# A change to a kernel

A Trainium2 kernel in Tile. Each change is traced through the code before it is run; then its result is given, and at the end why.

## The inputs

From the reference program:

~~~python
D_MODEL = 1024
BATCH = 1
SEQ = 1024
DEPTH = 1
PLE_DIM = 256
LRU_WIDTH = D_MODEL
LRU_BLOCKS = 8
LRU_BLOCK = LRU_WIDTH // LRU_BLOCKS
CONV_WIDTH = 4
LRU_C = 8.0
GLA_HEADS = 4
GLA_DK = D_MODEL // 2 // GLA_HEADS
GLA_DV = D_MODEL // GLA_HEADS
GLA_GATE_RANK = 16
GLA_TAU = 16.0
GLA_CHUNK = 64
PEER_HEADS = 8
PEER_KEYS = 128
PEER_EXPERTS = PEER_KEYS * PEER_KEYS
PEER_TOPK = 16
PEER_QDIM = 128
PEER_HALF = PEER_QDIM // 2
PEER_TOKEN_BLOCK = 128
DN_ALPHA = (2.0 * DEPTH) ** 0.25
DN_BETA = (8.0 * DEPTH) ** -0.25
LN_EPS = 1e-5
RMS_EPS = 1e-6
IN_SPLITS = (LRU_WIDTH, LRU_WIDTH, GLA_HEADS * GLA_DK, GLA_HEADS * GLA_DK,
             GLA_HEADS * GLA_DV, GLA_HEADS * GLA_DV, GLA_GATE_RANK, D_MODEL, D_MODEL)
IN_WIDTH = sum(IN_SPLITS)
kernel_name = "hawk_gla_peer_deepnorm_hybrid"
_first_inputs = setup_inputs
~~~

The reference program's inputs, by name, type and shape:

~~~text
x: float32 [1, 1024, 1024]
p: float32 [1, 1, 1024, 256]
w_in: float32 [1, 1024, 7184]
conv_w: float32 [1, 4, 1024]
conv_b: float32 [1, 1024]
lru_wr: float32 [1, 8, 128, 128]
lru_br: float32 [1, 8, 128]
lru_wi: float32 [1, 8, 128, 128]
lru_bi: float32 [1, 8, 128]
lru_lambda: float32 [1, 1024]
gla_wf2: float32 [1, 16, 512]
gla_bf: float32 [1, 512]
gla_norm_g: float32 [1, 1024]
w_out: float32 [1, 1024, 1024]
ln1_g: float32 [1, 1024]
ln1_b: float32 [1, 1024]
peer_wq: float32 [1, 1024, 1024]
peer_subkeys: float32 [1, 8, 2, 128, 64]
peer_u: float32 [1, 16384, 1024]
peer_v: float32 [1, 16384, 1024]
ple_gate_w: float32 [1, 1024, 1024]
ple_proj_w: float32 [1, 256, 1024]
ln2_g: float32 [1, 1024]
ln2_b: float32 [1, 1024]
~~~

## The kernel

This version passes the check below. Parts that the changes do not touch are left out, as marked.

~~~python
from contextlib import ExitStack
import concourse.bass as bass
import concourse.tile as tile
from concourse import mybir
from concourse.masks import make_identity
from concourse._compat import with_exitstack
F32 = mybir.dt.float32
F32R = mybir.dt.float32r
BF16 = mybir.dt.bfloat16
I32 = mybir.dt.int32
U32 = mybir.dt.uint32
AF = mybir.ActivationFunctionType
ALU = mybir.AluOpType
AX = mybir.AxisListType
PSUM = bass.MemoryType.PSUM
P = 128
T = 1024
D = 1024
KD = D // P
HT = 512
UT = 256
NH = T // HT
TT = HT // P
HEADS = 8
TOPK = 16
NSEL = HEADS * TOPK
KEYS = 128
ALPHA = 2.0 ** 0.25
LN_EPS = 1e-5
RMS_EPS = 1e-6
NEG = -3.0e38
ROWS = 6
RING = 10
RATE = (0.75, 0.5, 0.65)
ORDER = "GABGAGAGBGAGBGBGG"
LEVELS = (1, 2, 4, 8, 16, 32, 64)
@with_exitstack
def kernel_body(ctx: ExitStack, tc: tile.TileContext, a: dict, out: bass.AP, tap=None):
    nc = tc.nc
    const = ctx.enter_context(tc.tile_pool(name="const", bufs=1))
    acts = ctx.enter_context(tc.tile_pool(name="acts", bufs=1))
    peer = ctx.enter_context(tc.tile_pool(name="peer", bufs=1))
    keep = ctx.enter_context(tc.tile_pool(name="keep", bufs=3))
    rt = ctx.enter_context(tc.tile_pool(name="rt", bufs=1))
    small = ctx.enter_context(tc.tile_pool(name="small", bufs=2))
    gath = ctx.enter_context(tc.tile_pool(name="gath", bufs=ROWS))
    ps_f = ctx.enter_context(tc.tile_pool(name="ps_f", bufs=1, space=PSUM))
    dram = ctx.enter_context(tc.tile_pool(name="dram", bufs=1, space=bass.MemoryType.DRAM))
    mctx = ctx.enter_context(ExitStack())
    lru = mctx.enter_context(tc.tile_pool(name="lru", bufs=2))
    gla = mctx.enter_context(tc.tile_pool(name="gla", bufs=1))
    wpool = mctx.enter_context(tc.tile_pool(name="wpool", bufs=2))
    mconst = mctx.enter_context(tc.tile_pool(name="mconst", bufs=1))
    psg = mctx.enter_context(tc.tile_pool(name="psg", bufs=1, space=PSUM))
    ps = mctx.enter_context(tc.tile_pool(name="ps", bufs=1, space=PSUM))
    x1_d = dram.tile([T // P, P, D], F32, name="x1_d")
    base_d = dram.tile([T // P, P, D], F32, name="base_d")
    g_d = dram.tile([KEYS // 8, P, HT // 16, 8, 16], F32, name="g_d")
    sc_d = dram.tile([T // P, P, HEADS, 2 * KEYS], F32, name="sc_d")
    def pz(name):
        return ps.tile([P, 512], F32, name=name, tag="pz", bufs=3)
    ident = const.tile([P, P], F32, name="ident")
    make_identity(nc, ident)
    ones = mconst.tile([P, 1], F32, name="ones")
    nc.vector.memset(ones, 1.0)
    zeros_bf = mconst.tile([P, P], BF16, name="zeros_bf")
    nc.vector.memset(zeros_bf, 0.0)
    def load(name, src, shape):
        t = mconst.tile(shape, F32, name=name)
        nc.sync.dma_start(t, src)
        return t
    conv_w = load("conv_w", a["conv_w"], [P, 8, 4])
    conv_b = load("conv_b", a["conv_b"], [P, 8])
# ... lines 74 to 78 left out
    wf2 = load("gla_wf2", a["gla_wf2"], [16, 512])
    wfl = load("w_flow", a["w_flow"], [P, KD, 16])
    subk = load("subkeys", a["subkeys"], [P, HEADS, KEYS])
    nc.vector.tensor_scalar(gla_g, gla_g, 0.5, None, op0=ALU.mult)
    def row_bcast(t, src):
        nc.sync.dma_start(t, bass.AP(tensor=src.tensor, offset=src.offset, ap=[[0, P], [1, D]]))
        return t
    iota128 = const.tile([P, P], F32, name="iota128")
    nc.gpsimd.iota(iota128, pattern=[[1, P]], base=0, channel_multiplier=0, allow_small_or_imprecise_dtypes=True)
    iota16 = const.tile([P, TOPK], F32, name="iota16")
    nc.gpsimd.iota(iota16, pattern=[[1, TOPK]], base=0, channel_multiplier=0, allow_small_or_imprecise_dtypes=True)
    jcol = mconst.tile([P, 1], I32, name="jcol")
    nc.gpsimd.iota(jcol, pattern=[[0, 1]], base=0, channel_multiplier=1)
    j32i = mconst.tile([P, 1], I32, name="j32i")
    nc.vector.tensor_single_scalar(j32i, jcol, 31, op=ALU.bitwise_and)
    irow = mconst.tile([P, 32], I32, name="irow")
    nc.gpsimd.iota(irow, pattern=[[1, 32]], base=0, channel_multiplier=0)
    lmask = mconst.tile([P, 6, 32], F32, name="lmask")
    jsh = mconst.tile([P, 1], I32, name="jsh")
    ish = mconst.tile([P, 32], I32, name="ish")
    jf = mconst.tile([P, 1], F32, name="jf")
    i_f = mconst.tile([P, 32], F32, name="i_f")
# ... lines 101 to 114 left out
    bmask = mconst.tile([P, 4], F32, name="bmask")
# ... lines 116 to 118 left out
    c4 = mconst.tile([P, 8], F32, name="c4")
    e0 = mconst.tile([P, 8], F32, name="e0")
    e1 = mconst.tile([P, 8], F32, name="e1")
    e2 = mconst.tile([P, 8], F32, name="e2")
    nc.scalar.activation(e0, lam, AF.Abs)
    nc.scalar.activation(e0, e0, AF.Exp, scale=-1.0)
# ... lines 125 to 129 left out
    for n in (15, 13, 11, 9, 7, 5, 3, 1):
        nc.vector.tensor_mul(e2, e2, e1)
        nc.vector.tensor_scalar(e2, e2, 1.0 / n, None, op0=ALU.add)
    nc.vector.scalar_tensor_tensor(e2, e2, 2.0, e0, op0=ALU.mult, op1=ALU.mult)
    nc.vector.tensor_scalar(c4, lam, -1.0, 0.0, op0=ALU.mult, op1=ALU.max)
    nc.vector.tensor_add(c4, c4, e2)
    nc.vector.tensor_scalar(c4, c4, 4.0, None, op0=ALU.mult)
    nz = mconst.tile([P, 8], F32, name="nz")
    nc.vector.tensor_scalar(nz, c4, -2.0, None, op0=ALU.mult)
    half = mconst.tile([P, 1], F32, name="half")
    nc.vector.memset(half, 0.5)
    minus1 = mconst.tile([P, 1], F32, name="minus1")
    nc.vector.memset(minus1, -1.0)
    ngla_bf = mconst.tile([P, 4], F32, name="ngla_bf")
    nc.vector.tensor_scalar(ngla_bf, gla_bf, -1.0, None, op0=ALU.mult)
    QS, KS = {}, {}
    for lv in (1, 2, 4, 8, 16):
        QS[lv] = mconst.tile([P, UT], F32, name=f"qs{lv}")
        nc.gpsimd.memset(QS[lv], 0.0)
        if lv > 1:
            KS[lv] = mconst.tile([P, UT], F32, name=f"ks{lv}")
            nc.gpsimd.memset(KS[lv], 0.0)
    eps_r = mconst.tile([P, 1], F32, name="eps_r")
    nc.vector.memset(eps_r, RMS_EPS)
    eps_l = const.tile([P, 1], F32, name="eps_l")
    nc.vector.memset(eps_l, LN_EPS)
    flow = {"it": None, "credit": 0.0, "rate": 0.0, "routing": False}
    def pump(t):
        if flow["it"] is None:
            return
        flow["credit"] += t * flow["rate"]
        while flow["credit"] > 0:
            try:
                flow["credit"] -= next(flow["it"])
            except StopIteration:
                flow["it"] = None
                return
    def split(h, l, src):
        nc.scalar.activation(h, src, AF.Copy)
        nc.vector.tensor_tensor(l, src, h, op=ALU.subtract)
    def mm3(o, wh, wl, xh, xl, first, last):
        nc.tensor.matmul(o, wh, xh, start=first, stop=False)
        nc.tensor.matmul(o, wh, xl, start=False, stop=False)
        nc.tensor.matmul(o, wl, xh, start=False, stop=last)
    def weights(src, name, shape):
        raw = wpool.tile(shape, F32, name=f"raw_{name}", tag="wraw")
        nc.sync.dma_start(raw, src)
        h = wpool.tile(shape, F32R, name=f"wh_{name}", tag="wh")
        l = wpool.tile(shape, F32R, name=f"wl_{name}", tag="wl")
        split(h, l, raw)
        return h, l
    def matT(src, X, name):
        wh, wl = weights(src, name, [P, KD, P])
        o = pz(f"p{name}")
        for k in range(KD):
            mm3(o, wh[:, k], wl[:, k], X[0][:, k], X[1][:, k], k == 0, k == KD - 1)
        pump(5.2)
        return o
    def rows(X):
        return [[x[:, k] for k in range(KD)] for x in X]
    def mat(src, X, name, kd, done):
        o = [pz(f"p{name}{c}").rearrange("p (c e) -> p c e", c=2) for c in range(TT // 2)]
        n = max(kd // 4, 1)
        kk = kd // n
        W = [weights(src[:, j * kk:(j + 1) * kk], name, [P, kk, 256]) for j in range(n)]
        for c in range(TT):
            ts = slice(c * P, (c + 1) * P)
            for k in range(kd):
                wh, wl = W[k // kk]
                mm3(o[c // 2][:, c % 2], X[0][k][:, ts], X[1][k][:, ts], wh[:, k % kk], wl[:, k % kk],
                    k == 0, k == kd - 1)
            done(c, o[c // 2][:, c % 2])
            pump(0.33 * kd)
    conv_tail = mconst.tile([P, 8, 3], F32, name="conv_tail")
    nc.vector.memset(conv_tail, 0.0)
    h_last = mconst.tile([P, 8], F32, name="h_last")
    nc.vector.memset(h_last, 0.0)
    S = []
    for h in range(4):
        s_t = mconst.tile([P, 256], F32, name=f"S{h}")
        nc.vector.memset(s_t, 0.0)
        S.append(s_t)
    def lru_block(hf, n, X, m):
        zx = lru.tile([P, 3 + HT], F32, name="zx")
# ... lines 214 to 216 left out
        ua = lru.tile([P, HT], F32, name="ua")
        nc.scalar.activation(ua, o, AF.Identity, bias=conv_b[:, n:n + 1], scale=conv_w[:, n, 3:4])
        if hf + 1 < NH:
            nc.vector.tensor_copy(conv_tail[:, n], zx[:, HT:HT + 3])
        wri = lru.tile([P, 2, P], F32, name="wri")
# ... lines 222 to 230 left out
        r = lru.tile([P, HT], F32, name="r")
        nc.scalar.activation(r, pr, AF.Sigmoid, bias=lru_br[:, n:n + 1])
        iu = lru.tile([P, HT], F32, name="iu")
        nc.scalar.activation(iu, pi, AF.Sigmoid, bias=lru_bi[:, n:n + 1])
        nc.vector.tensor_mul(iu, iu, ua)
        c0 = lru.tile([P, HT], F32, name="c0", tag="gy")
        nc.scalar.activation(c0, r, AF.Exp, scale=nz[:, n:n + 1])
        nc.scalar.activation(r, r, AF.Tanh, scale=c4[:, n:n + 1])
        nc.scalar.activation(c0, c0, AF.Identity, bias=half, scale=0.5)
        c = lru.tile([P, HT], F32, name="c")
# ... lines 241 to 245 left out
        nc.scalar.activation(c, c, AF.Identity, bias=minus1, scale=-2.0)
# ... lines 247 to 251 left out
        gy = lru.tile([P, HT], F32, name="gy")
# ... lines 253 to 256 left out
        tg = lru.tile([P, HT], F32, name="tg", tag="gy")
        nc.scalar.activation(tg, o, AF.Tanh, scale=0.5)
        nc.vector.scalar_tensor_tensor(m[:, n], tg, 1.0, iu, op0=ALU.add, op1=ALU.mult)
        yield
    def gla_flow(X):
        wh = gla.tile([P, KD, 16], F32R, name="wfh")
        wl = gla.tile([P, KD, 16], F32R, name="wfl_")
        split(wh, wl, wfl)
        o = pz("pfl")
        for k in range(KD):
            mm3(o[:16], wh[:, k], wl[:, k], X[0][:, k], X[1][:, k], k == 0, k == KD - 1)
        fl = gla.tile([16, HT], F32, name="fl")
        nc.scalar.activation(fl, o[:16], AF.Copy)
        return fl
    def gla_head(hf, h, X, fl, m):
        o = pz("pf")
        nc.tensor.matmul(o, wf2[:, h * P:(h + 1) * P], fl, start=True, stop=True)
        al = gla.tile([P, HT], F32, name="al")
        ab = gla.tile([P, HT], F32, name="ab")
        nc.scalar.activation(ab, o, AF.Abs, bias=gla_bf[:, h:h + 1])
        nc.scalar.activation(al, o, AF.Relu, bias=ngla_bf[:, h:h + 1], scale=-1.0)
        nc.scalar.activation(ab, ab, AF.Exp, scale=-1.0)
        nc.scalar.activation(ab, ab, AF.Ln, bias=1.0)
        nc.vector.tensor_add(al, al, ab)
        c0 = gla.tile([P, HT], F32, name="c0", tag="tr")
        nc.scalar.activation(c0, al, AF.Exp, scale=-1.0 / 16.0)
        nc.scalar.activation(al, al, AF.Tanh, scale=-1.0 / 32.0)
        nc.scalar.activation(c0, c0, AF.Identity, bias=half, scale=0.5)
        nc.vector.scalar_tensor_tensor(al, al, 1.0, c0, op0=ALU.subtract, op1=ALU.mult)
        nc.vector.scalar_tensor_tensor(al, al, 2.0, c0, op0=ALU.add, op1=ALU.mult)
        nc.scalar.activation(al, al, AF.Identity, bias=minus1, scale=2.0)
        o = matT(a["w_z"][16 + h], X, "zq")
        q_ = gla.tile([P, HT], F32, name="q_")
        nc.scalar.activation(q_, o, AF.Copy, scale=128.0 ** -0.5)
        o = matT(a["w_z"][20 + h], X, "zk")
        k_ = gla.tile([P, HT], F32, name="k_")
        nc.scalar.activation(k_, o, AF.Copy)
        v = gla.tile([P, TT, 256], F32, name="v")
        def v_done(c, o):
            nc.scalar.activation(v[:, c], o, AF.Copy)
        mat(a["w_v"][h], rows(X), "zv", KD, v_done)
        yield
        oT = gla.tile([P, 2, HT], F32, name="oT")
# ... lines 300 to 305 left out
        sq = gla.tile([P, 2, HT], F32, name="sq", tag="v")
# ... lines 307 to 311 left out
        rn = gla.tile([P, TT], F32, name="rn")
# ... lines 313 to 321 left out
        for e in range(2):
            n = 2 * h + e
            o = matT(a["w_z"][32 + n], X, "gr")
            tr = gla.tile([P, HT], F32, name="tr")
# ... lines 326 to 329 left out
            tb = gla.tile([P, HT], F32, name="tb", tag="tr")
# ... lines 331 to 334 left out
    def gla_unit(hf, h, u, Pd, q, k_, v, oT):
        qs, ks = {}, {}
        Qd = gla.tile([P, UT], F32, name="Qd")
        for s in LEVELS:
# ... lines 339 to 348 left out
            else:
                qo = qs[s] = gla.tile([P, nb, s], F32, name=f"qs{s}")
                ko = ks[s] = gla.tile([P, nb, s], F32, name=f"ks{s}")
# ... lines 352 to 360 left out
        qP = gla.tile([P, UT], F32, name="qP")
# ... lines 362 to 364 left out
        for c in range(UT // P):
            cs = slice(c * P, (c + 1) * P)
            g = u * (UT // P) + c
            pA = psg.tile([P, 320], F32, name="pA")
            A = pA[:, :P]
            B = pA[:, P:].rearrange("p (l i) -> p l i", i=32)
# ... lines 371 to 383 left out
            Bm = gla.tile([P, 6, 32], F32, name="Bm")
            nc.vector.tensor_mul(Bm, B, lmask)
            Dg = gla.tile([P, 32], F32, name="Dg")
            nc.vector.tensor_reduce(Dg, Bm.rearrange("p l i -> p i l"), axis=AX.X, op=ALU.add)
            AT = gla.tile([P, 4, 32], F32, name="AT", bufs=2)
# ... lines 389 to 391 left out
            po = psg.tile([P, 2, P], F32, name="po")
# ... lines 393 to 397 left out
            if hf + 1 < NH or g + 1 < TT:
                pk = psg.tile([P, 384], F32, name="pk")
                nc.tensor.transpose(pk[:, :P], Qd[:, cs], ident)
                kT = gla.tile([P, P], F32, name="kT", bufs=2)
# ... lines 402 to 407 left out
    def act_split(name):
        h = acts.tile([P, KD, HT], F32R, name=f"{name}h", tag="acth")
        l = acts.tile([P, KD, HT], F32R, name=f"{name}l", tag="actl")
        return h, l
    def mixer(hf):
        X = act_split("x")
        for k in range(KD):
            raw = wpool.tile([P, HT], F32, name="xraw", tag="wraw")
            nc.sync.dma_start(raw, a["xT"][:, k, hf * HT:(hf + 1) * HT])
            split(X[0][:, k], X[1][:, k], raw)
        m = gla.tile([P, KD, HT], F32, name="m")
        fl = gla_flow(X)
        for h in range(4):
            A = lru_block(hf, 2 * h, X, m)
            B = lru_block(hf, 2 * h + 1, X, m)
            G = gla_head(hf, h, X, fl, m)
            for x in ORDER:
                next({"A": A, "B": B, "G": G}[x])
            for x in (A, B, G):
                assert next(x, None) is None
        if tap:
            tap(f"m{hf}", m)
        return m
    def layer_norm(y, o, g, b, w):
        st = small.tile([P, 2, 6], F32, name=f"st{w}")
        for j in range(2):
            nc.vector.bn_stats(st[:, j], y[:, j * 512:(j + 1) * 512])
        mv = small.tile([P, 2], F32, name=f"mv{w}")
        nc.vector.bn_aggr(mv, st)
        rs = small.tile([P, 1], F32, name=f"rs{w}")
        nc.scalar.activation(rs, mv[:, 1:2], AF.Sqrt, bias=eps_l)
        nc.vector.reciprocal(rs, rs)
        nc.vector.tensor_scalar(o, y, mv[:, 0:1], rs, op0=ALU.subtract, op1=ALU.mult)
        nc.vector.tensor_mul(o, o, g)
        nc.vector.tensor_add(o, o, b)
    def post(hf, m):
        M = act_split("m")
        for k in range(KD):
            nc.scalar.activation(M[0][:, k], m[:, k], AF.Copy, scale=0.5)
            nc.vector.scalar_tensor_tensor(M[1][:, k], m[:, k], 0.5, M[0][:, k], op0=ALU.mult, op1=ALU.subtract)
        y = gla.tile([P, TT, D], F32, name="y", tag="m")
        for c in range(TT):
            t0 = hf * HT + c * P
            nc.sync.dma_start(y[:, c], a["x"][t0:t0 + P])
        for j in range(4):
            js = slice(j * 256, (j + 1) * 256)
            def mix_done(c, o):
                nc.vector.scalar_tensor_tensor(y[:, c, js], y[:, c, js], ALPHA, o, op0=ALU.mult, op1=ALU.add)
            mat(a["w_out"][j], rows(M), "mix", KD, mix_done)
        X = act_split("x1")
        ln1_g = row_bcast(gla.tile([P, D], F32, name="ln1_g", tag="v"), a["ln1_g"])
        ln1_b = row_bcast(gla.tile([P, D], F32, name="ln1_b", tag="oT"), a["ln1_b"])
        for c in range(TT):
            layer_norm(y[:, c], y[:, c], ln1_g, ln1_b, 1)
            nc.sync.dma_start(x1_d[hf * TT + c], y[:, c])
            for k4 in range(2):
                o = pz("pt")
                for k in range(4):
                    kk = 4 * k4 + k
                    nc.tensor.transpose(o[:, k * P:(k + 1) * P], y[:, c, kk * P:(kk + 1) * P], ident)
                ov = o.rearrange("p (k t) -> p k t", k=4)
                split(X[0][:, 4 * k4:4 * k4 + 4, c * P:(c + 1) * P], X[1][:, 4 * k4:4 * k4 + 4, c * P:(c + 1) * P], ov)
        if tap:
            tap(f"x1_{hf}", y)
        for h in range(HEADS):
            o = matT(a["peer_wq"][h], X, "pq")
            qh = gla.tile([P, HT], F32, name="qh", tag="q_")
            nc.scalar.activation(qh, o, AF.Copy)
            sc = gla.tile([P, TT, 256], F32, name="sc_st", tag="v")
            o = [pz(f"psc{hp}") for hp in range(2)]
            for c in range(TT):
                ts = slice(c * P, (c + 1) * P)
                for hp in range(2):
                    pp = slice(64 * hp, 64 * hp + 64)
                    nc.tensor.matmul(o[hp][:, ts], qh[pp, ts], subk[pp, h], start=True, stop=True)
            for hp in range(2):
                nc.scalar.activation(sc[:, :, hp * KEYS:(hp + 1) * KEYS], o[hp].rearrange("p (c k) -> p c k", c=TT), AF.Copy)
            for c in range(TT):
                nc.sync.dma_start(sc_d[hf * TT + c, :, h], sc[:, c])
        E = []
        for k in range(2):
            raw = wpool.tile([P, HT], F32, name="eraw", tag="wraw")
            nc.sync.dma_start(raw, a["pT"][:, k, hf * HT:(hf + 1) * HT])
            E.append(raw)
        Eh = [gla.tile([P, HT], F32R, name=f"Eh{k}", tag=t) for k, t in ((0, "al"), (1, "ab"))]
        El = [gla.tile([P, HT], F32R, name=f"El{k}", tag=t) for k, t in ((0, "q_"), (1, "k_"))]
        for k in range(2):
            split(Eh[k], El[k], E[k])
        R = []
        for j in range(4):
            js = slice(j * 256, (j + 1) * 256)
            if hf:
                while flow["routing"]:
                    next(flow["it"])
                drain(route(hf * TT + j, True, R))
            tg = gla.tile([P, TT, 256], F32, name="tge", tag="oT")
            def gate_done(c, o):
                nc.scalar.activation(tg[:, c], o, AF.Tanh, scale=0.5)
            mat(a["ple_gate_w"][j], rows(X), "plg", KD, gate_done)
            def proj_done(c, o):
                nc.vector.scalar_tensor_tensor(tg[:, c], tg[:, c], 1.0, o, op0=ALU.add, op1=ALU.mult)
                nc.vector.scalar_tensor_tensor(tg[:, c], y[:, c, js], 2.0 * ALPHA, tg[:, c], op0=ALU.mult, op1=ALU.add)
                nc.sync.dma_start(base_d[hf * TT + c, :, js], tg[:, c])
            mat(a["ple_proj_w"][j], (Eh, El), "plp", 2, proj_done)
        return X, R
    def drain(it):
        for _ in it:
            pass
    HG = 4
    def route(ti, dense, R):
        flow["routing"] = True
        gate = rt.tile([P, NSEL], F32, name="gate_d", tag="w") if dense else keep.tile([P, NSEL], F32, name="gate")
        v16 = rt.tile([P, 2 * HEADS, TOPK], F32, name="v16")
        i16 = rt.tile([P, 2 * HEADS, TOPK], U32, name="i16")
        for g in range(HEADS // HG):
            sc = rt.tile([P, 2 * HG, KEYS], F32, name="sc")
            nc.sync.dma_start(sc, sc_d[ti, :, g * HG:(g + 1) * HG].rearrange("p h (two k) -> p (h two) k", two=2))
            for m in range(2 * HG):
                n = 2 * HG * g + m
# ... lines 527 to 530 left out
                nc.vector.max_index(i16[:, n, 8:16], v16[:, n, 8:16], sc[:, m])
                yield 1.0
        i16f = rt.tile([P, 2 * HEADS, TOPK], F32, name="i16f")
        nc.vector.tensor_copy(i16f, i16)
        v2 = v16.rearrange("p (h two) k -> p h two k", two=2)
        i2 = i16f.rearrange("p (h two) k -> p h two k", two=2)
        cand = rt.tile([P, HEADS, 80], F32, name="cand", tag="sc")
        nc.vector.tensor_tensor(cand[:, :, 0:16], v2[:, :, 1, :], v2[:, :, 0, 0:1].to_broadcast([P, HEADS, 16]), op=ALU.add)
        nc.vector.tensor_tensor(cand[:, :, 16:72].rearrange("p h (i j) -> p h i j", j=8),
                                v2[:, :, 0, 1:8, None].to_broadcast([P, HEADS, 7, 8]),
                                v2[:, :, 1, None, 0:8].to_broadcast([P, HEADS, 7, 8]), op=ALU.add)
        nc.vector.tensor_tensor(cand[:, :, 72:80], v2[:, :, 0, 8:16], v2[:, :, 1, 0:1].to_broadcast([P, HEADS, 8]), op=ALU.add)
        yield 1.0
        bs = rt.tile([P, HEADS, TOPK], F32, name="bs")
        bp = rt.tile([P, HEADS, TOPK], U32, name="bp")
        for h in range(HEADS):
            cf = cand[:, h]
            nc.vector.max(bs[:, h, 0:8], cf)
# ... lines 549 to 551 left out
            nc.vector.max_index(bp[:, h, 8:16], bs[:, h, 8:16], cf)
            yield 0.7
        rk = rt.tile([P, 2, NSEL], U32, name="rk")
        bpf = bp.rearrange("p h k -> p (h k)")
        nc.vector.tensor_single_scalar(rk[:, 0], bpf, 3, op=ALU.logical_shift_right)
        nc.vector.tensor_single_scalar(rk[:, 1], bpf, 7, op=ALU.bitwise_and)
        rkf = rt.tile([P, 2, NSEL], F32, name="rkf")
        nc.vector.tensor_copy(rkf, rk)
        w = rt.tile([P, NSEL], F32, name="w", tag="w2")
        e8 = rt.tile([P, NSEL], F32, name="e8")
        nc.vector.tensor_copy(w, bpf)
        nc.vector.tensor_scalar(w, w, -72.0, 0.0, op0=ALU.add, op1=ALU.max)
        nc.vector.tensor_scalar(e8, rkf[:, 0], 1.0, 8.0, op0=ALU.is_equal, op1=ALU.mult)
        nc.vector.tensor_add(rkf[:, 1], rkf[:, 1], e8)
        nc.vector.tensor_sub(rkf[:, 1], rkf[:, 1], w)
        nc.vector.tensor_scalar(rkf[:, 0], rkf[:, 0], -1.0, 0.0, op0=ALU.add, op1=ALU.max)
        nc.vector.tensor_add(rkf[:, 0], rkf[:, 0], w)
        yield 1.5
        keys = rt.tile([P, 2, NSEL], F32, name="keys", tag="rk")
        B4 = [P, HG, TOPK, TOPK]
        for g in range(HEADS // HG):
            hs = slice(g * HG, (g + 1) * HG)
            for p in range(2):
                rv = rkf[:, p].rearrange("p (h k) -> p h k", k=TOPK)[:, hs]
                eq = rt.tile(B4, F32, name="eq", tag="sc")
                nc.vector.tensor_tensor(eq, rv[:, :, :, None].to_broadcast(B4),
                                        iota16[:, None, None, :].to_broadcast(B4), op=ALU.is_equal)
                nc.vector.tensor_tensor(eq, eq, i2[:, hs, p, None, :].to_broadcast(B4), op=ALU.mult)
                nc.vector.tensor_reduce(keys[:, p].rearrange("p (h k) -> p h k", k=TOPK)[:, hs], eq, axis=AX.X, op=ALU.add)
                yield 3.4
        gv = gate.rearrange("p (h k) -> p h k", h=HEADS)
        nc.vector.tensor_tensor(gv, bs, bs[:, :, 0:1].to_broadcast([P, HEADS, TOPK]), op=ALU.subtract)
        nc.scalar.activation(gv, gv, AF.Exp)
        sm = rt.tile([P, HEADS], F32, name="sm")
        nc.vector.tensor_reduce(sm, gv, axis=AX.X, op=ALU.add)
        nc.vector.reciprocal(sm, sm)
        nc.vector.tensor_tensor(gv, gv, sm[:, :, None].to_broadcast([P, HEADS, TOPK]), op=ALU.mult)
        if dense:
            o = pz("pidx")
            T3 = acts.tile([P, 3, P], F32, name="T3", bufs=TT)
            for n, x in enumerate((keys[:, 0], keys[:, 1], gate)):
                nc.tensor.transpose(o[:, n * P:(n + 1) * P], x, ident)
            nc.scalar.activation(T3, o[:, :3 * P].rearrange("p (n t) -> p n t", n=3), AF.Copy)
            R.append(T3)
            flow["routing"] = False
            return
        idf = rt.tile([P, NSEL], F32, name="idf", tag="e8")
        nc.vector.scalar_tensor_tensor(idf, keys[:, 0], float(KEYS), keys[:, 1], op0=ALU.mult, op1=ALU.add)
        idx = keep.tile([P, NSEL], I32, name="idx")
        nc.vector.tensor_copy(idx, idf)
        o = ps_f.tile([P, D], F32, name="pidx", tag="ffn")
        nc.tensor.transpose(o[:, :P], idf, ident)
        idxT = keep.tile([P, P], I32, name="idxT")
        nc.vector.tensor_copy(idxT, o[:, :P])
        if tap:
            tap(f"idx{ti}", idx)
            tap(f"gate{ti}", gate)
        R.append((idx, idxT, gate))
        flow["routing"] = False
        yield 1.0
    def gather_u(ti, idx, idxT, gate, H):
        x1 = peer.tile([P, D], F32, name="x1g")
        nc.sync.dma_start(x1, x1_d[ti])
        hid = small.tile([P, NSEL], F32, name="hid")
        for s in range(NSEL):
            ug = gath.tile([P, D], F32, name="ug", tag="rows")
            nc.gpsimd.indirect_dma_start(out=ug, out_offset=None, in_=a["peer_u"],
                                         in_offset=bass.IndirectOffsetOnAxis(ap=idx[:, s:s + 1], axis=0))
            nc.vector.scalar_tensor_tensor(ug, ug, 1.0, x1, op0=ALU.mult, op1=ALU.mult, accum_out=hid[:, s:s + 1])
            yield 1.46
        if tap:
            tap(f"hid{ti}", hid)
        nc.scalar.activation(hid, hid, AF.Gelu)
        nc.vector.tensor_mul(hid, hid, gate)
        H.append(hid)
    def gather_v(ti, idx, idxT, gate, H):
        ffn = ps_f.tile([P, D], F32, name="ffn")
        nc.tensor.transpose(ffn[:, :P], H[0], ident)
        pw = small.tile([P, P], F32, name="pw")
        nc.scalar.activation(pw, ffn[:, :P], AF.Copy)
        N = 4
        for ph in range(32 // N):
            w32 = peer.tile([P, 4, N, 32], F32, name="w32", bufs=2)
            nc.vector.memset(w32, 0.0)
            for c in range(4):
                dst = w32[:, c].rearrange("p r e -> p (r e)")[:, ph * N:ph * N + (N - 1) * 33 + 1:33]
                nc.vector.tensor_copy(dst, pw[:, 32 * c + ph * N:32 * c + ph * N + N])
            for r in range(N):
                for c in range(4):
                    t = 32 * c + ph * N + r
                    vg = gath.tile([P, D], F32, name="vg", tag="rows")
                    nc.gpsimd.indirect_dma_start(out=vg, out_offset=None, in_=a["peer_v"],
                                                 in_offset=bass.IndirectOffsetOnAxis(ap=idxT[:, t:t + 1], axis=0))
                    for e in range(2):
                        nc.tensor.matmul(ffn[32 * c:32 * c + 32, e * 512:(e + 1) * 512], w32[:, c, r],
                                         vg[:, e * 512:(e + 1) * 512], start=ph == 0 and r == 0,
                                         stop=ph == 32 // N - 1 and r == N - 1, skip_group_check=True)
                    yield 1.46
        finish(ti, ffn)
    def weave(*its):
        its = list(its)
        while its:
            for it in list(its):
                x = next(it, None)
                if x is None:
                    its.remove(it)
                else:
                    yield x
    def chain(*its):
        for it in its:
            yield from it
    def gathers(n):
        R, H = [], [[] for _ in range(n)]
        yield from route(0, False, R)
        for c in range(n + 1):
            its = []
            if c < n:
                its.append(gather_u(c, *R[c], H[c]))
            if c + 1 < n:
                its.append(route(c + 1, False, R))
            if c > 0:
                its.append(gather_v(c - 1, *R[c - 1], H[c - 1]))
            yield from weave(*its)
    def finish(ti, ffn):
        ln2_g = row_bcast(gath.tile([P, D], F32, name="ln2_g", tag="rows"), a["ln2_g"])
        ln2_b = row_bcast(gath.tile([P, D], F32, name="ln2_b", tag="rows"), a["ln2_b"])
        bt = gath.tile([P, D], F32, name="bt", tag="rows")
        nc.sync.dma_start(bt, base_d[ti])
        for e in range(2):
            es = slice(e * 512, (e + 1) * 512)
            nc.vector.scalar_tensor_tensor(bt[:, es], bt[:, es], 0.5, ffn[:, es], op0=ALU.mult, op1=ALU.add)
        layer_norm(bt, bt, ln2_g, ln2_b, 2)
        nc.sync.dma_start(out[ti * P:(ti + 1) * P], bt)
    def dense_gates(R, g_p, hps):
        for tb in range(HT // 16):
            T3 = R[tb * 16 // P]
            gs = g_p.tile([P, KEYS, 16], F32, name="gst", tag="g")
            for q in range(4):
                o = hps.tile([P, 4, KEYS], F32, name="pg", tag="h")
                for r in range(4):
                    t = (tb * 16 + q * 4 + r) % P
                    oj = g_p.tile([P, P], F32, name="oj", bufs=4)
                    nc.vector.tensor_scalar(oj, iota128, T3[:, 1, t:t + 1], None, op0=ALU.is_equal)
                    oi = g_p.tile([P, P], F32, name="oi", bufs=4)
                    nc.vector.tensor_scalar(oi, iota128, T3[:, 0, t:t + 1], T3[:, 2, t:t + 1], op0=ALU.is_equal,
                                            op1=ALU.mult)
                    nc.tensor.matmul(o[:, r], oj, oi, start=True, stop=True)
                nc.scalar.activation(gs[:, :, 4 * q:4 * q + 4].rearrange("p i t -> p t i"), o, AF.Copy)
                pump(0.9)
            nc.sync.dma_start(g_d[:, :, tb].rearrange("g j i t -> j g (i t)"),
                              gs.rearrange("p (g i) t -> p g (i t)", i=8))
    def dense(X, R):
        with ExitStack() as dctx:
            g_p = dctx.enter_context(tc.tile_pool(name="g_p", bufs=2))
            d_p = dctx.enter_context(tc.tile_pool(name="d_p", bufs=3))
            hps = dctx.enter_context(tc.tile_pool(name="hps", bufs=2, space=PSUM))
            vps = dctx.enter_context(tc.tile_pool(name="vps", bufs=4, space=PSUM))
            acc = [d_p.tile([P, D], F32, name=f"acc{c}", bufs=1) for c in range(TT)]
            dense_gates(R, g_p, hps)
            NG = KEYS // 8
            def split_d(src, name, shape):
                raw = d_p.tile(shape, F32, name=f"{name}r")
                nc.sync.dma_start(raw, src)
                h = d_p.tile(shape, F32R, name=f"{name}h")
                l = d_p.tile(shape, F32R, name=f"{name}l")
                split(h, l, raw)
                return h, l
            def load_g(g):
                G = []
                for q in range(2):
                    t = g_p.tile([P, 16, 8, 16], F32, name="gt", tag="g")
                    nc.sync.dma_start(t, g_d[g, :, 16 * q:16 * q + 16])
                    G.append(t)
                return G
            def hidden(g, i, G):
                o = hps.tile([P, HT], F32, name="ph", tag="h")
# ... lines 728 to 731 left out
                w = d_p.tile([P, HT], F32, name="w", bufs=2)
# ... lines 733 to 736 left out
                wh = d_p.tile([P, HT], F32R, name="wdh", bufs=RING)
                wl = d_p.tile([P, HT], F32R, name="wdl", bufs=RING)
# ... lines 739 to 741 left out
            def value(g, W, e):
                es = slice(e * 512, (e + 1) * 512)
                o = [vps.tile([P, 512], F32, name=f"pv{c}", tag="v") for c in range(TT)]
                for i in range(8):
                    r = (8 * g + i) * P
                    vh, vl = split_d(a["peer_v"][r:r + P, es], "v", [P, 512])
                    for c in range(TT):
                        ts = slice(c * P, (c + 1) * P)
                        mm3(o[c], W[i][0][:, ts], W[i][1][:, ts], vh, vl, i == 0, i == 7)
                    pump(2.6)
                for c in range(TT):
                    if g == 0:
                        nc.vector.tensor_copy(acc[c][:, es], o[c])
                    else:
                        nc.vector.tensor_add(acc[c][:, es], acc[c][:, es], o[c])
            G = load_g(0)
            W = [hidden(0, i, G) for i in range(8)]
            for g in range(NG):
                value(g, W, 0)
                Wn = []
                if g + 1 < NG:
                    G = load_g(g + 1)
# ... lines 764 to 767 left out
                W = Wn
            if flow["it"] is not None:
                drain(flow["it"])
            for c in range(TT):
                finish(TT + c, acc[c])
    m = mixer(0)
    post(0, m)
    flow["it"] = gathers(TT)
    for _ in range(24):
        next(flow["it"])
    flow["rate"] = RATE[0]
    m = mixer(1)
    flow["rate"] = RATE[1]
    X, R = post(1, m)
    mctx.close()
    flow["rate"] = RATE[2]
    dense(X, R)
def layouts(np, i):
    def c(x):
        return np.ascontiguousarray(x)
    def cols(w, n):
        k = w.shape[0] // P
        return c(w.reshape(k, P, n, w.shape[1] // n).transpose(2, 1, 0, 3))
    g = {n: np.asarray(v) for n, v in i.items()}
    w = g["w_in"][0]
    o = {}
    o["xT"] = c(g["x"][0].T.reshape(KD, P, T).transpose(1, 0, 2))
    o["x"] = c(g["x"][0])
    o["w_z"] = cols(np.concatenate([w[:, :5120], w[:, 5136:]], axis=1), 56)
    o["w_flow"] = c(w[:, 5120:5136].reshape(KD, P, 16).transpose(1, 0, 2))
    o["conv_w"] = c(g["conv_w"][0].reshape(4, 8, P).transpose(2, 1, 0))
    for n in ("conv_b", "lru_br", "lru_bi", "lru_lambda", "gla_norm_g"):
        o[n] = c(g[n][0].reshape(8, P).T)
    o["gla_bf"] = c(g["gla_bf"][0].reshape(4, P).T)
    o["gla_wf2"] = c(g["gla_wf2"][0])
    o["lru_wri"] = c(np.stack([g["lru_wr"][0], g["lru_wi"][0]], axis=2))
    o["w_v"] = cols(w[:, 3072:4096], 4)
    o["w_out"] = cols(g["w_out"][0], 4)
    o["ple_gate_w"] = cols(g["ple_gate_w"][0], 4)
    o["ple_proj_w"] = cols(g["ple_proj_w"][0], 4)
    o["peer_wq"] = cols(g["peer_wq"][0], 8)
    for n in ("ln1_g", "ln1_b", "ln2_g", "ln2_b"):
        o[n] = c(g[n][0])
    o["subkeys"] = c(g["peer_subkeys"][0].transpose(1, 3, 0, 2).reshape(P, HEADS, KEYS))
    o["pT"] = c(g["p"][0, 0].T.reshape(2, P, T).transpose(1, 0, 2))
    o["uT"] = c(g["peer_u"][0].reshape(KEYS, KEYS, KD, P).transpose(0, 3, 2, 1))
    o["peer_u"] = c(g["peer_u"][0])
    o["peer_v"] = c(g["peer_v"][0])
    return o
def kernel(**inputs):
# ... lines 818 to 824 left out
    for name, x in layouts(_np, inputs).items():
        arrays[f"in_{name}_dram"] = x
        args[name] = nc.dram_tensor(f"in_{name}_dram", x.shape, _mybir.dt.from_np(x.dtype), kind="ExternalInput").ap()
    o = nc.dram_tensor("out_0_dram", (T, D), _mybir.dt.float32, kind="ExternalOutput").ap()
# ... lines 829 to 833 left out
~~~

## The check

Each version is built for the chip and then run in the instruction-level simulator with its race detector on. The run must end, and the outputs must be finite and agree with the reference within bounds. A version can fail by a data race, a semaphore race, a deadlock, NaN or inf, wrong values, a read of memory that it has not written, or a refusal by the build. The simulator fills memory that was never written with NaN and refuses most reads of bytes that still belong to an earlier tile. Tile gives a tile its slot at its first write; tiles of one tag take their slots in the order in which the code first writes them, while other ready work may be reordered; a deadlock over slots is found when the kernel is built. The race detector takes semaphore waits and drains, with what follows from them, as order. Queue order serves between TensorE's matmuls and transposes, except in the row-tile case below; on another engine it does not order a compute instruction's write after an earlier compute instruction's read, whatever the distance. It also counts as data races, when nothing orders them, two engines on one PSUM bank and 32-partition quadrant, reads included; two matmuls from different row tiles of one tiling mode into one bank and quadrant; and two Pool instructions in which different Q7 cores both read or both write the same 16 partitions, the cores being counted from each operand's start partition. A wait on an engine's compute instruction covers its earlier compute instructions. Most reads of SBUF or PSUM bytes last written under another tensor's name are refused, padding included.

## Change 1, to the kernel above

~~~diff
--- before.py
+++ after.py
@@ -31,7 +31,10 @@
 NEG = -3.0e38
 ROWS = 6
 RING = 10
-RATE = (0.75, 0.5, 0.65)
+RATE = (0.8, 0.4, 0.4, 1.0)
+GT = (0, 1, 6, 7)
+DT = (4, 5, 2, 3)
+DT_AT = ((2,), (3,), (), (), ())
 ORDER = "GABGAGAGBGAGBGBGG"
 LEVELS = (1, 2, 4, 8, 16, 32, 64)
 @with_exitstack
@@ -47,16 +50,18 @@
     ps_f = ctx.enter_context(tc.tile_pool(name="ps_f", bufs=1, space=PSUM))
     dram = ctx.enter_context(tc.tile_pool(name="dram", bufs=1, space=bass.MemoryType.DRAM))
     mctx = ctx.enter_context(ExitStack())
-    lru = mctx.enter_context(tc.tile_pool(name="lru", bufs=2))
     gla = mctx.enter_context(tc.tile_pool(name="gla", bufs=1))
     wpool = mctx.enter_context(tc.tile_pool(name="wpool", bufs=2))
     mconst = mctx.enter_context(tc.tile_pool(name="mconst", bufs=1))
-    psg = mctx.enter_context(tc.tile_pool(name="psg", bufs=1, space=PSUM))
     ps = mctx.enter_context(tc.tile_pool(name="ps", bufs=1, space=PSUM))
+    lctx = mctx.enter_context(ExitStack())
+    lru = lctx.enter_context(tc.tile_pool(name="lru", bufs=2))
+    psg = lctx.enter_context(tc.tile_pool(name="psg", bufs=1, space=PSUM))
     x1_d = dram.tile([T // P, P, D], F32, name="x1_d")
     base_d = dram.tile([T // P, P, D], F32, name="base_d")
     g_d = dram.tile([KEYS // 8, P, HT // 16, 8, 16], F32, name="g_d")
     sc_d = dram.tile([T // P, P, HEADS, 2 * KEYS], F32, name="sc_d")
+    xs_d = dram.tile([2, P, KD, HT // 2], F32, name="xs_d")
     def pz(name):
         return ps.tile([P, 512], F32, name=name, tag="pz", bufs=3)
     ident = const.tile([P, P], F32, name="ident")
@@ -440,7 +445,7 @@
         nc.vector.tensor_scalar(o, y, mv[:, 0:1], rs, op0=ALU.subtract, op1=ALU.mult)
         nc.vector.tensor_mul(o, o, g)
         nc.vector.tensor_add(o, o, b)
-    def post(hf, m):
+    def post(hf, m, scored, block):
         M = act_split("m")
         for k in range(KD):
             nc.scalar.activation(M[0][:, k], m[:, k], AF.Copy, scale=0.5)
@@ -484,6 +489,7 @@
                 nc.scalar.activation(sc[:, :, hp * KEYS:(hp + 1) * KEYS], o[hp].rearrange("p (c k) -> p c k", c=TT), AF.Copy)
             for c in range(TT):
                 nc.sync.dma_start(sc_d[hf * TT + c, :, h], sc[:, c])
+            scored(h)
         E = []
         for k in range(2):
             raw = wpool.tile([P, HT], F32, name="eraw", tag="wraw")
@@ -493,13 +499,9 @@
         El = [gla.tile([P, HT], F32R, name=f"El{k}", tag=t) for k, t in ((0, "q_"), (1, "k_"))]
         for k in range(2):
             split(Eh[k], El[k], E[k])
-        R = []
         for j in range(4):
             js = slice(j * 256, (j + 1) * 256)
-            if hf:
-                while flow["routing"]:
-                    next(flow["it"])
-                drain(route(hf * TT + j, True, R))
+            block(j)
             tg = gla.tile([P, TT, 256], F32, name="tge", tag="oT")
             def gate_done(c, o):
                 nc.scalar.activation(tg[:, c], o, AF.Tanh, scale=0.5)
@@ -509,14 +511,18 @@
                 nc.vector.scalar_tensor_tensor(tg[:, c], y[:, c, js], 2.0 * ALPHA, tg[:, c], op0=ALU.mult, op1=ALU.add)
                 nc.sync.dma_start(base_d[hf * TT + c, :, js], tg[:, c])
             mat(a["ple_proj_w"][j], (Eh, El), "plp", 2, proj_done)
-        return X, R
+        return X
     def drain(it):
         for _ in it:
             pass
     HG = 4
     def route(ti, dense, R):
         flow["routing"] = True
-        gate = rt.tile([P, NSEL], F32, name="gate_d", tag="w") if dense else keep.tile([P, NSEL], F32, name="gate")
+        if dense:
+            K3 = acts.tile([P, 3, P], F32, name="K3", bufs=TT)
+            gate = K3[:, 2]
+        else:
+            gate = keep.tile([P, NSEL], F32, name="gate")
         v16 = rt.tile([P, 2 * HEADS, TOPK], F32, name="v16")
         i16 = rt.tile([P, 2 * HEADS, TOPK], U32, name="i16")
         for g in range(HEADS // HG):
@@ -567,7 +573,7 @@
         nc.vector.tensor_scalar(rkf[:, 0], rkf[:, 0], -1.0, 0.0, op0=ALU.add, op1=ALU.max)
         nc.vector.tensor_add(rkf[:, 0], rkf[:, 0], w)
         yield 1.5
-        keys = rt.tile([P, 2, NSEL], F32, name="keys", tag="rk")
+        keys = K3[:, :2] if dense else rt.tile([P, 2, NSEL], F32, name="keys", tag="rk")
         B4 = [P, HG, TOPK, TOPK]
         for g in range(HEADS // HG):
             hs = slice(g * HG, (g + 1) * HG)
@@ -587,12 +593,7 @@
         nc.vector.reciprocal(sm, sm)
         nc.vector.tensor_tensor(gv, gv, sm[:, :, None].to_broadcast([P, HEADS, TOPK]), op=ALU.mult)
         if dense:
-            o = pz("pidx")
-            T3 = acts.tile([P, 3, P], F32, name="T3", bufs=TT)
-            for n, x in enumerate((keys[:, 0], keys[:, 1], gate)):
-                nc.tensor.transpose(o[:, n * P:(n + 1) * P], x, ident)
-            nc.scalar.activation(T3, o[:, :3 * P].rearrange("p (n t) -> p n t", n=3), AF.Copy)
-            R.append(T3)
+            R[ti] = K3
             flow["routing"] = False
             return
         idf = rt.tile([P, NSEL], F32, name="idf", tag="e8")
@@ -606,7 +607,7 @@
         if tap:
             tap(f"idx{ti}", idx)
             tap(f"gate{ti}", gate)
-        R.append((idx, idxT, gate))
+        R[ti] = (idx, idxT, gate)
         flow["routing"] = False
         yield 1.0
     def gather_u(ti, idx, idxT, gate, H):
@@ -660,18 +661,19 @@
     def chain(*its):
         for it in its:
             yield from it
-    def gathers(n):
-        R, H = [], [[] for _ in range(n)]
-        yield from route(0, False, R)
-        for c in range(n + 1):
-            its = []
-            if c < n:
-                its.append(gather_u(c, *R[c], H[c]))
-            if c + 1 < n:
-                its.append(route(c + 1, False, R))
+    def gathers():
+        H = {t: [] for t in GT}
+        yield from route(GT[0], False, R)
+        for c in range(len(GT) + 1):
+            its, rs = [], []
+            if c < len(GT):
+                its.append(gather_u(GT[c], *R[GT[c]], H[GT[c]]))
+            if c + 1 < len(GT):
+                rs.append(route(GT[c + 1], False, R))
+            rs += [route(t, True, R) for t in DT_AT[c]]
             if c > 0:
-                its.append(gather_v(c - 1, *R[c - 1], H[c - 1]))
-            yield from weave(*its)
+                its.append(gather_v(GT[c - 1], *R[GT[c - 1]], H[GT[c - 1]]))
+            yield from weave(*its, chain(*rs))
     def finish(ti, ffn):
         ln2_g = row_bcast(gath.tile([P, D], F32, name="ln2_g", tag="rows"), a["ln2_g"])
         ln2_b = row_bcast(gath.tile([P, D], F32, name="ln2_b", tag="rows"), a["ln2_b"])
@@ -682,32 +684,43 @@
             nc.vector.scalar_tensor_tensor(bt[:, es], bt[:, es], 0.5, ffn[:, es], op0=ALU.mult, op1=ALU.add)
         layer_norm(bt, bt, ln2_g, ln2_b, 2)
         nc.sync.dma_start(out[ti * P:(ti + 1) * P], bt)
-    def dense_gates(R, g_p, hps):
-        for tb in range(HT // 16):
-            T3 = R[tb * 16 // P]
-            gs = g_p.tile([P, KEYS, 16], F32, name="gst", tag="g")
+    def dense_gates(n, g_b, gps):
+        K3 = R[DT[n]]
+        o = gps.tile([P, 512], F32, name="pk3", tag="g")
+        for j in range(3):
+            nc.tensor.transpose(o[:, j * P:(j + 1) * P], K3[:, j], ident)
+        T3 = g_b.tile([P, 3, P], F32, name="T3")
+        nc.scalar.activation(T3, o[:, :3 * P].rearrange("p (n t) -> p n t", n=3), AF.Copy)
+        N3 = g_b.tile([P, 3, P], F32, name="N3")
+        nc.scalar.activation(N3, o[:, :3 * P].rearrange("p (n t) -> p n t", n=3), AF.Copy, scale=-1.0)
+        for tb in range(P // 16):
+            gs = g_b.tile([P, KEYS, 16], F32, name="gst", tag="g")
             for q in range(4):
-                o = hps.tile([P, 4, KEYS], F32, name="pg", tag="h")
+                o = gps.tile([P, 4, KEYS], F32, name="pg", tag="g")
                 for r in range(4):
-                    t = (tb * 16 + q * 4 + r) % P
-                    oj = g_p.tile([P, P], F32, name="oj", bufs=4)
-                    nc.vector.tensor_scalar(oj, iota128, T3[:, 1, t:t + 1], None, op0=ALU.is_equal)
-                    oi = g_p.tile([P, P], F32, name="oi", bufs=4)
-                    nc.vector.tensor_scalar(oi, iota128, T3[:, 0, t:t + 1], T3[:, 2, t:t + 1], op0=ALU.is_equal,
-                                            op1=ALU.mult)
+                    t = tb * 16 + q * 4 + r
+                    tt = slice(t, t + 1)
+                    oj = g_b.tile([P, P], F32, name="oj", bufs=4)
+                    nc.vector.tensor_scalar(oj, iota128, T3[:, 1, tt], None, op0=ALU.is_equal)
+                    oi = g_b.tile([P, P], F32, name="oi", bufs=4)
+                    if r % 2:
+                        nc.vector.tensor_scalar(oi, iota128, T3[:, 0, tt], T3[:, 2, tt], op0=ALU.is_equal, op1=ALU.mult)
+                    else:
+                        nc.scalar.activation(oi, iota128, AF.Abs, bias=N3[:, 0, tt])
+                        nc.scalar.activation(oi, oi, AF.Relu, bias=T3[:, 2, tt], scale=N3[:, 2, tt])
                     nc.tensor.matmul(o[:, r], oj, oi, start=True, stop=True)
                 nc.scalar.activation(gs[:, :, 4 * q:4 * q + 4].rearrange("p i t -> p t i"), o, AF.Copy)
                 pump(0.9)
-            nc.sync.dma_start(g_d[:, :, tb].rearrange("g j i t -> j g (i t)"),
+            nc.sync.dma_start(g_d[:, :, n * P // 16 + tb].rearrange("g j i t -> j g (i t)"),
                               gs.rearrange("p (g i) t -> p g (i t)", i=8))
-    def dense(X, R):
+            yield
+    def dense(X):
         with ExitStack() as dctx:
             g_p = dctx.enter_context(tc.tile_pool(name="g_p", bufs=2))
             d_p = dctx.enter_context(tc.tile_pool(name="d_p", bufs=3))
             hps = dctx.enter_context(tc.tile_pool(name="hps", bufs=2, space=PSUM))
             vps = dctx.enter_context(tc.tile_pool(name="vps", bufs=4, space=PSUM))
             acc = [d_p.tile([P, D], F32, name=f"acc{c}", bufs=1) for c in range(TT)]
-            dense_gates(R, g_p, hps)
             NG = KEYS // 8
             def split_d(src, name, shape):
                 raw = d_p.tile(shape, F32, name=f"{name}r")
@@ -769,19 +782,45 @@
             if flow["it"] is not None:
                 drain(flow["it"])
             for c in range(TT):
-                finish(TT + c, acc[c])
-    m = mixer(0)
-    post(0, m)
-    flow["it"] = gathers(TT)
-    for _ in range(24):
-        next(flow["it"])
-    flow["rate"] = RATE[0]
+                finish(DT[c], acc[c])
+    R = {}
+    def start(h):
+        if h == HEADS - 1:
+            flow["it"] = gathers()
+            flow["rate"] = RATE[0]
+    def nothing(j):
+        pass
+    X = post(0, mixer(0), start, nothing)
+    for n in range(2):
+        nc.sync.dma_start(xs_d[n], X[n][:, :, HT // 2:].bitcast(F32))
+    flow["rate"] = RATE[1]
     m = mixer(1)
-    flow["rate"] = RATE[1]
-    X, R = post(1, m)
+    flow["rate"] = RATE[2]
+    lctx.close()
+    with ExitStack() as gctx:
+        g_b = gctx.enter_context(tc.tile_pool(name="g_b", bufs=2))
+        gps = gctx.enter_context(tc.tile_pool(name="gps", bufs=2, space=PSUM))
+        def after(n):
+            while DT[n] not in R:
+                next(flow["it"])
+            return dense_gates(n, g_b, gps)
+        first = chain(after(2), after(3))
+        def scored(h):
+            next(first)
+            next(first)
+        def block(j):
+            if j < 2:
+                while flow["routing"]:
+                    next(flow["it"])
+                drain(route(DT[j], True, R))
+            else:
+                drain(dense_gates(j - 2, g_b, gps))
+        X = post(1, m, scored, block)
     mctx.close()
-    flow["rate"] = RATE[2]
-    dense(X, R)
+    for n in range(2):
+        nc.sync.dma_start(X[n][:, :, HT // 2:].bitcast(F32), xs_d[n])
+    flow["rate"] = RATE[3]
+    dense(X)
 def layouts(np, i):
     def c(x):
         return np.ascontiguousarray(x)
~~~

### Trace

1. The diff, in order.
- Constants: four rates; `GT = (0, 1, 6, 7)` are the gathered tiles, `DT = (4, 5, 2, 3)` the dense ones, and `DT_AT` gives the dense routes per stage.
- Pools: `lru` and `psg` move into `lctx`, opened last inside `mctx`. DRAM tile `xs_d` [2, P, 8, 256] is new.
- `post` takes callbacks `scored(h)` and `block(j)` and returns only X.
- `route`: dense results go to `K3` (acts, 4 slots of 1536 bytes) instead of `gate_d`, `keys` and T3. `R` becomes a dict.
- `gathers` runs over `GT`, with routes chained.
- `dense_gates` becomes a generator per tile, with transposes into `gps`, tiles T3 and N3, and half of the `oi` builds on ScalarE.
- `finish(DT[c], ...)`, a new driver, a save of X's second half to `xs_d`, and a reload before `dense`.

2. Pool nesting and PSUM. `lctx` is the innermost context and closes before `gctx` opens. Banks in the mixer: ps_f 2, pz 3, psg 3 (`pA`, `po`, `pk`), total 8. In post(1): ps_f 2, pz 3, gps 2, total 7. Closed.

3. SBUF of `g_b` against the `lru` pool it replaces. g_b: gst 2 x 8192 = 16384, T3 and N3 4 x 1536 = 6144, oj and oi 8 x 512 = 4096, total 26624 bytes. Printed lru tiles: zx 2060, ua 2048, wri 1024, r, iu, c and gy 4 x 2048, so 13324 x 2 = 26648 bytes. g_b fits in what lru gave up. Acts is level: K3 takes T3's 6144 bytes.

4. K3. Does a slot get reused while live? Four dense routes (2, 3, 4, 5) meet `bufs=TT` = 4, so none is reused. `keys = K3[:, :2]` is filled by the reductions, `gate = K3[:, 2]` by `gv`; all three planes are written before `R[ti] = K3`. Closed for a route whose scores exist.

5. The new `oi`. `Abs(iota + N3[:,0])` gives d = |iota - key|; `Relu(-gate*d + gate)` gives gate at d = 0 and at most 0, clipped to 0, for d >= 1. This equals `is_equal` times gate, as gate is a positive softmax. The bias and scale are [P, 1] SBUF operands, which the Trainium skill's ScalarE page allows. Index `n * P // 16 + tb` gives 0..7 for tile 4, up to 24..31 for tile 3, matching the columns of X. Closed.

6. X across halves. post(0) columns 256..511 are tiles 2 and 3. They are saved to `xs_d` before mixer(1)'s `act_split` takes the slot. post(1) columns 0..255 are tiles 4 and 5; after it, columns 256..511 are overwritten from `xs_d`. The order matches DT. The DMA sees F32 on both sides, so no cast is asked of the sync queue. Whether the builder accepts F32R matmul data that last came through a bitcast DMA is not stated by the Trainium skill; the bits are the earlier rounded ones.

7. Are the scores in `sc_d` written before each route reads them? The writer is `nc.sync.dma_start(sc_d[hf * TT + c, :, h], sc[:, c])` in `post`. Tiles 0..3 are written in post(0), tiles 4..7 only in post(1). The reader is `nc.sync.dma_start(sc, sc_d[ti, :, g * HG:(g + 1) * HG]...)` in `route`.
- `start` creates the generator at h = 7 of post(0), after the last `sc_d` write of that half. route(0) is served.
- Stage c = 0: gather_u(0), chain(route(1), route(2)). All in half 0.
- Stage c = 1: gather_u(1); `rs.append(route(GT[2], False, R))` is route(6); `rs += [route(3, True, R)]`; then gather_v(0). The chain runs route(6) to its end before route(3) starts.

8. When does stage 1 run relative to post(1)? By pumping alone: route(0) costs about 39, stage 0 about 187 + 39 + 38, so about 300 credits. Printed pumps give 52.8 x 0.8 = 42 in post(0) and about 209 x 0.4 = 83 in mixer(1), with unseen pumps in left-out lines, so pumping alone does not settle it. The driver does. Before `X = post(1, ...)` stands `first = chain(after(2), after(3))`. `after` has no yield, so both arguments are evaluated there. after(2) loops until `DT[2]` = 2 is in R, which is satisfied in stage 0. after(3) runs `while DT[n] not in R: next(flow["it"])` with DT[3] = 3.

9. R[3] is set only at the end of route(3), which by step 7 comes after all of route(6). So, whatever the unseen pumps do, route(6) is traced in full before post(1) is called. Its first DMA reads `sc_d[6, :, 0:4]`, and the only writer, with hf = 1 and c = 2, comes later in program order. Could the dependency tracker save it? It orders a later write behind an earlier read; it cannot turn that read into one of future bytes. `sc_d[6]` is read unwritten on every schedule. Tile 6 is a different index from any half 0 write, so no stale value stands there either.

10. What would follow from it if the load were let through: the max and index work on junk, then indices for tile 6 from it. If stage 2 were reached early, `x1_d[6]` would be exposed likewise. The fault at the score load comes first.

11. Remaining places. `scored` calls `next(first)` 16 times for two generators of 8 yields each; no StopIteration. `block(j)` for j = 0, 1 routes tiles 4 and 5 after scoring; `dense_gates(0)` and `(1)` run at j = 2, 3 with both present. `while flow["routing"]` keeps the rt tiles from being interleaved. All closed.

12. Weighing: the certain fault is route(6) loading `sc_d[6]` before post(1) writes it, forced by the eager `after(3)` and by route(6) standing ahead of route(3) in the chain. The bitcast reload of X is only an open doubt about the builder. The forecast is a failure by a read of never-written DRAM; a report as NaN is the nearest alternative label.

Verdict before the run: it reads memory that it has not written, or goes out of bounds (chance of passing: 4 in 100).

### Result

The version produced NaN or inf.

~~~text
NonfiniteError: sc_d_102 has 131072 nan elements, 100%
~~~

## Trying a fix

Steps 7 to 9 found this: `after(3)` forces route(6) ahead of post(1). In the message, `sc_d_102` is `sc_d`, and the 131072 NaN elements are the first load, `sc_d[6, :, 0:4]`: 128 x 4 x 256. A repair needs route(3) first and route(6) held, against pumps too.

~~~diff
--- before.py
+++ after.py
@@ -35,5 +35,5 @@
 GT = (0, 1, 6, 7)
 DT = (4, 5, 2, 3)
-DT_AT = ((2,), (3,), (), (), ())
+DT_AT = ((2, 3), (), (), (), ())
 ORDER = "GABGAGAGBGAGBGBGG"
 LEVELS = (1, 2, 4, 8, 16, 32, 64)
@@ -159,5 +159,5 @@
     eps_l = const.tile([P, 1], F32, name="eps_l")
     nc.vector.memset(eps_l, LN_EPS)
-    flow = {"it": None, "credit": 0.0, "rate": 0.0, "routing": False}
+    flow = {"it": None, "credit": 0.0, "rate": 0.0, "routing": False, "ready": False}
     def pump(t):
         if flow["it"] is None:
@@ -662,4 +662,8 @@
         for it in its:
             yield from it
+    def route_scored(ti):
+        while ti >= TT and not flow["ready"]:
+            yield flow["credit"]
+        yield from route(ti, False, R)
     def gathers():
         H = {t: [] for t in GT}
@@ -670,5 +674,5 @@
                 its.append(gather_u(GT[c], *R[GT[c]], H[GT[c]]))
             if c + 1 < len(GT):
-                rs.append(route(GT[c + 1], False, R))
+                rs.append(route_scored(GT[c + 1]))
             rs += [route(t, True, R) for t in DT_AT[c]]
             if c > 0:
@@ -814,4 +818,5 @@
                     next(flow["it"])
                 drain(route(DT[j], True, R))
+                flow["ready"] = j == 1
             else:
                 drain(dense_gates(j - 2, g_b, gps))
~~~

Stage 0 now routes tiles 1, 2 and 3 from written scores, so `after(3)` ends there. Routes 6 and 7 start only after `block(1)`. Yielding the credit ends a waiting `pump`, so it cannot spin. The later pumps of post(1) give about 39 credits, far short of `finish(6)` and its `base_d[6]`. No tile or slot is added. The remaining risk is a hidden fault in the new dense path or a slot order. Chance of passing: 82 in 100.

The patched version passed the check.

The run confirms order and values in the simulator; the patched version was not run on a chip. The patch cures the fault, but holds route(6) longer than its scores need: they exist after `scored(7)`, while `ready` waits for `block(1)`. Until then a `pump` that meets the waiting route forfeits what is left of its credit, even where the gathers beside it could go on. The 39 credits are recounted, not measured.

## Why change 1 failed

The rule comes from the code and the message: a float32 read of a DRAM tile that is placed before the tile's only write in program order gets the NaN fill, if nothing else has written those bytes, since dependency tracking cannot make it wait for a later write. Before the change `gathers(TT)` routed only tiles 0 to 3, and the dense routes ran after scoring. A chip would be harmed: route(6) would select experts from whatever DRAM held (not run).

The trace in hindsight. Step 9 decided it and holds. Step 12 kept NaN as the alternative report, and NaN is what the message gives.

Step 8 is false in "Printed pumps give ... about 209 x 0.4 = 83 in mixer(1)". Printed pumps there are 4 x (4 x 5.2 + 4 x 2.64), where 4 x 2.64 = 10.56 is `zv`, so 125.4, times 0.4 about 50; 209 needs `lru_block` calls in left-out lines. The finding did not rest on it.

The patched version keeps the bitcast reload of X and passed, so step 6's builder doubt is settled. Step 10's `x1_d[6]` exposure is absent there, since gather_u(6) waits for the held route(6).

To carry over. When a generator is given work from a later phase, find every place that forces it forward, argument evaluation included, and check that each DRAM tile it loads has its write emitted before that point.
